# A change to a kernel

A Trainium2 kernel in Tile. Each change is traced through the code before it is run; then its result is given, and at the end why.

## The inputs

From the reference program:

~~~python
D_MODEL = 1024
BATCH = 1
SEQ = 1024
DEPTH = 1
DEC_BATCH = 8
DEC_SEQ = 1
PAST_LEN = 2048
PAGE_SIZE = 128
WINDOW = 128
ATT_BLOCK = 128
HEAD_DIM = 64
N_Q_HEADS = 8
N_KV_HEADS = 2
GQA_GROUP = N_Q_HEADS // N_KV_HEADS
ATT_WIDTH = N_Q_HEADS * HEAD_DIM
KV_WIDTH = N_KV_HEADS * HEAD_DIM
N_BUCKETS = 32
MAX_DISTANCE = WINDOW
M_HEADS = 4
M_DV = (D_MODEL // 2) // M_HEADS
M_DK = M_DV // 2
M_WIDTH = M_HEADS * M_DV
M_QK_WIDTH = M_HEADS * M_DK
MLSTM_CHUNK = 64
D_FF = -(-8 * D_MODEL // (3 * 256)) * 256
N_IN = ATT_WIDTH + 2 * KV_WIDTH + 2 * M_QK_WIDTH + 2 * M_WIDTH + 2 * M_HEADS + 2 * D_MODEL
EPS = 1e-6
NEG = -1e30
kernel_name = 'hybrid_swa_sink_mlstm_decoder_step'
_drawn_inputs = setup_inputs
def setup_inputs(seed: int = 0) -> dict:
    key = jax.random.key(seed)
    ks = jax.random.split(key, 24)
    f32 = jnp.float32
    def nrm(k, shape, scale):
        return scale * jax.random.normal(k, shape, f32)
    win_buf = min(WINDOW, PAST_LEN)
    b_if = jnp.stack([nrm(ks[9], (DEPTH, M_HEADS), 0.1),
                      jnp.linspace(3.0, 6.0, M_HEADS)[None, :] + nrm(ks[10], (DEPTH, M_HEADS), 0.1)], axis=1)
    return {
        'x_prompt': nrm(ks[0], (BATCH, SEQ, D_MODEL), 1.0),
        'x_sample': nrm(ks[1], (DEC_BATCH, DEC_SEQ, D_MODEL), 1.0),
        'cache_k_win': nrm(ks[2], (DEPTH, DEC_BATCH, win_buf, N_KV_HEADS, HEAD_DIM), 1.0),
        'cache_v_win': nrm(ks[3], (DEPTH, DEC_BATCH, win_buf, N_KV_HEADS, HEAD_DIM), 1.0),
        'state_mlstm_C': nrm(ks[4], (DEPTH, DEC_BATCH, M_HEADS, M_DV, M_DK), 0.1),
        'state_mlstm_n': nrm(ks[5], (DEPTH, DEC_BATCH, M_HEADS, M_DK), 0.1),
        'state_mlstm_m': nrm(ks[6], (DEPTH, DEC_BATCH, M_HEADS), 1.0),
        'rel_bias': nrm(ks[7], (N_BUCKETS, N_Q_HEADS), 0.1),
        'w_in': nrm(ks[8], (DEPTH, D_MODEL, N_IN), D_MODEL ** -0.5),
        'b_if': b_if,
        'sinks': nrm(ks[11], (DEPTH, N_Q_HEADS), 0.5),
        'g_attn_norm': 1.0 + nrm(ks[12], (DEPTH, D_MODEL), 0.05),
        'g_head': 1.0 + nrm(ks[13], (DEPTH, M_WIDTH), 0.05),
        'w_att_out': nrm(ks[14], (DEPTH, ATT_WIDTH, D_MODEL), ATT_WIDTH ** -0.5),
        'w_mlstm_out': nrm(ks[15], (DEPTH, M_WIDTH, D_MODEL), M_WIDTH ** -0.5),
        'w_out': nrm(ks[16], (DEPTH, D_MODEL, D_MODEL), D_MODEL ** -0.5),
        'g_ffn_norm': 1.0 + nrm(ks[17], (DEPTH, D_MODEL), 0.05),
        'w_gate': nrm(ks[18], (DEPTH, D_MODEL, D_FF), D_MODEL ** -0.5),
        'w_up': nrm(ks[19], (DEPTH, D_MODEL, D_FF), D_MODEL ** -0.5),
        'w_down': nrm(ks[20], (DEPTH, D_FF, D_MODEL), D_FF ** -0.5),
        'g_final': 1.0 + nrm(ks[21], (D_MODEL,), 0.05),
    }
def setup_inputs(seed=0):
    import zlib
    import numpy as np
    out = dict(_drawn_inputs(seed))
    spreads = {}
    factors = {'rel_bias': 7.089, 'sinks': 8.0, 'g_head': 3.493}
    for name, (base, spread) in spreads.items():
        noise = np.random.default_rng([zlib.crc32(name.encode()), seed]).standard_normal(out[name].shape)
        drawn = base * np.exp(spread * noise) if base else spread * noise
        out[name] = __import__('jax').numpy.asarray(drawn.astype(out[name].dtype))
    for name, factor in factors.items():
        out[name] = (out[name] * factor).astype(out[name].dtype)
    return out
~~~

## The kernel

This version passes the check below. Parts that the changes do not touch are left out, as marked.

~~~python
# ... lines 1 to 3 stand in the diff
import concourse.bass as bass
import concourse.tile as tile
from concourse import mybir
from concourse._compat import with_exitstack
F32 = mybir.dt.float32
F32R = mybir.dt.float32r
BF16 = mybir.dt.bfloat16
AF = mybir.ActivationFunctionType
ALU = mybir.AluOpType
AX = mybir.AxisListType
PSUM = bass.MemoryType.PSUM
DRAM = bass.MemoryType.DRAM
P = 128
D = 1024
NP = 1024
NS = 8
NT = NP + NS
CW = 344
NCH = 3
CHUNKS = (0, 344), (344, 688), (688, 1032)
KD = D // P
NB = NP // P
# ... lines 26 to 34 stand in the diff
MS = (11, 2, 6)
AS = (6, 4, 2, 1, 2, 1)
ROWS = 8
PER_M = 4.85
Z_OFF = [0, 1, 2, 2, 3, 4, 0]
LAST = (4, 5)
WARM = (17, 3, 3, 4)
START = 4
PER_A = 2.7
AHEAD = 1
LEAD = 1
A_OFF = [0, 2, 3]
EVERY = (2, 2)
ET = mybir.EngineType
IN_ORDER = (ET.PE, ET.SP, ET.Pool)
C_Q, C_K, C_V, C_MQ, C_MK, C_MV, C_O, C_I, C_GA, C_GM = (
# ... lines 51 to 73 left out
def decoder_step(ctx, tc, x_prompt, x_sample, cache_k, cache_v, st_c, st_n, st_m, rel_bias, w_in, b_if, sinks,
# ... lines 75 to 81 left out
    hp = early.enter_context(tc.tile_pool(name="hp", bufs=4, side="right"))
# ... lines 83 to 89 left out
    dp = ctx.enter_context(tc.tile_pool(name="dp", bufs=1, space=DRAM))
    def U(name, dt=F32, shape=None):
        return up.tile(shape or [P, NT], dt, tag="u", name=name)
    def T(name, shape, dt=F32):
        return tp.tile(shape, dt, tag="t", name=name)
    def S(name, shape, bufs=None):
        return mp.tile(shape, F32, tag="s_" + name, name=name, **({"bufs": bufs} if bufs else {}))
# ... lines 97 to 102 left out
    def tt(eng, out, a, b, op):
        return eng.tensor_tensor(out=out, in0=a, in1=b, op=op)
# ... lines 105 to 109 left out
    ident, maskT, ones, grp4 = (cst[:, i * 128:(i + 1) * 128] for i in range(4))
# ... lines 111 to 116 left out
    gbc = U("gbc", shape=[P, D])
# ... lines 118 to 122 left out
        for _ in range(n):
            pe.matmul(wps, wz[:, 0:P], wz, start=True, stop=True)
    keep_warm(WARM[0])
    def x_load(t):
        xt = U(f"x{t}", shape=[P, D])
        sp.dma_start(xt[0:rows[t], :], x_tok[t])
        xs.append(xt)
    class Slice:
        def __init__(self, name, nk, srcs, width=P):
            self.name, self.nk, self.srcs, self.width = name, nk, srcs, width
# ... lines 133 to 135 left out
        def load(self):
            self.st = U("ws_" + self.name, shape=[P, 8 * P]) if self.own else wp.tile([P, 8 * P], F32, tag="ws", name="ws_" + self.name)
            for dst, src in self.srcs:
                sp.dma_start(dst(self.view(self.st)), src)
        def parts(self):
            if self.own:
                return [U(n + self.name, F32R, [P, 8 * P]) for n in ("wh_", "wl_")]
            return [wp.tile([P, 8 * P], F32R, tag=n, name=n + "_" + self.name) for n in ("wh", "wl")]
        def split(self):
            hi, lo = self.parts()
            n = self.nk * self.width
            m = 1 if n < 1024 else 2
            for i in range(m):
                ns = slice(i * n // m, (i + 1) * n // m)
                split(hi[:, ns], lo[:, ns], self.st[:, ns])
            self.w = self.view(hi), self.view(lo)
# ... lines 152 to 154 left out
    def gemm(ps, w, rhs, cs, tick=None):
# ... lines 156 to 163 left out
        for k in range(n):
            hh, hl = rhs[k]
            passes = [(w[1], hh), (w[0], hl), (w[0], hh)]
            for i, (a, b) in enumerate(passes):
# ... lines 168 to 170 left out
    def split(hi, lo, src):
        act.activation(hi, src, AF.Copy)
        tt(dve, lo, src, hi.bitcast(F32), ALU.subtract)
    wi = w_in[0]
    def head_slice(base, name):
        return wcols(wi, 0, KD, base, name)
    def q_slice(i):
        def src(kv):
            a = C_Q + kv * 256 + i * 64
            return wi[:, a:a + 64].rearrange("(k p) c -> p k c", p=P)
        return Slice(f"q{i}", KD, [(lambda t: t[:, :, 0:64], src(0)), (lambda t: t[:, :, 64:128], src(1))])
    class GateSlice(Slice):
        def __init__(self):
            Slice.__init__(self, "if", KD, [(whole, wi[:, C_I:C_I + 8].rearrange("(k p) c -> p k c", p=P))], width=8)
        def split(self):
            big, hi = self.parts()
            pool.memset(big.bitcast(F32), 0.0)
            split(hi[:, 0:64], hi[:, 64:128], self.st[:, 0:64])
            big = big.rearrange("p (k c) -> p k c", c=P)
            for q in range(4):
                pool.tensor_copy(big[:, :, 32 * q:32 * q + 4],
                                hi[:, 64 * (q // 2):64 * (q // 2) + 64].rearrange("p (k c) -> p k c", c=8)[:, :, 4 * (q % 2):4 * (q % 2) + 4].bitcast(F32))
            self.w = (big,)
    def att_slice(j):
        def src(kv):
            return w_att[0][kv * 256:kv * 256 + 256, j * P:(j + 1) * P].rearrange("(i d) c -> d i c", d=64)
        return Slice(f"wa{j}", 4, [(lambda t: t[0:64], src(0)), (lambda t: t[64:128], src(1))])
    class Side:
        def __init__(self):
            self.gens = []
        def add(self, *g):
            self.gens.extend(g)
        def step(self, n):
            while n > 0 and self.gens:
# ... lines 205 to 207 left out
                except StopIteration:
                    self.gens.pop(0)
        def drain(self):
            self.step(1 << 30)
    side = Side()
    mark = []
    line = set()
    def main_line(f, *a):
        n = len(nc.cur_bb.bb.instructions)
        f(*a)
        line.update(range(n, len(nc.cur_bb.bb.instructions)))
    class Tile:
        def __init__(self, prods, evac, per=0.0, before=None, pre=None, mm=None, after=None):
            self.prods, self.evac, self.per, self.before, self.pre, self.mm, self.after = prods, evac, per, before, pre, mm, after
    acc = [0.0]
    def start(tiles):
# ... lines 224 to 246 left out
        sl[0].split()
        norm_c(2, v2)
        sl[1].split()
        loads.pop(0).load()
        loads.pop(0).load()
        side.add(skewed([(t,) for t in range(3, NB + 1)], [norm_a, norm_b, norm_t, norm_c], [0, 1, 2, 3]), small_loads())
        return sl, loads, splits
    def run(tiles, jobs, sl, loads, splits):
        last = {}
        for n, (t, c) in enumerate(jobs):
            last[t] = n
        started = set()
        for n, (t, c) in enumerate(jobs):
# ... lines 260 to 267 left out
            def tick():
                acc[0] += rate
                if acc[0] >= 1.0 - 1e-9:
                    acc[0] -= 1.0
                    side.step(1)
            pss = []
            for i, (w, rhs) in enumerate(tile_.prods):
# ... lines 275 to 279 left out
                pss.append(ps)
                if last[t] == n and splits and not w.own:
                    main_line(splits.pop(0).split)
                    if loads:
                        loads.pop(0).load()
            main_line(tile_.evac, c, *pss)
            if tile_.after:
                tile_.after()
            if n + 2 < FIRST and len(sl) > FIRST and not mark:
                sl[n + 2].split()
            if n + 1 == START and not mark:
                mark.append(len(nc.cur_bb.bb.instructions))
    def call(f, *a):
        f(*a)
        yield
    def rstd(v):
        dve.tensor_scalar(v, v, 1.0 / D, EPS, op0=ALU.mult, op1=ALU.add)
        tt(pool, v, v, nhalf[0:v.shape[0], 0:v.shape[1]], ALU.pow)
    hhw = [hp.tile([P, 4, NT], F32R, tag="h", name=f"hh{g}") for g in range(2)]
    hlw = [hp.tile([P, 4, NT], F32R, tag="h", name=f"hl{g}") for g in range(2)]
    h = [(hhw[k // 4][:, k % 4, :], hlw[k // 4][:, k % 4, :]) for k in range(KD)]
    tiles, jobs = [], []
    def norm_a(t):
        n = rows[t]
        ss = S("xss", [P, 1], 4)
        jk = T(f"xq{t}", [P, D], BF16)
        act.activation(jk[0:n, :], xs[t][0:n, :], AF.Square, accum_out=ss[0:n, :])
        rstd(ss[0:n, :])
        xs[t] = (xs[t], ss)
    def norm_b(t, _=None):
# ... lines 310 to 312 left out
    def norm_t(t, _=None):
# ... lines 314 to 316 left out
        for g in range(2):
# ... lines 318 to 321 left out
            vs.append(v)
        return vs
    def norm_c(t, vs):
        ts_ = slice(t * P, t * P + rows[t])
        for g in range(2):
            split(hhw[g][:, :, ts_], hlw[g][:, :, ts_], vs[g])
    gcol = kp.tile([P, 12], F32, name="gcol")
    def gcol_job():
# ... lines 330 to 332 left out
        yield
# ... lines 334 to 336 left out
    ra, rb_, rc, rd_, re_, rw = (U("row" + n) for n in "abcdew")
    igr, lfr, rst, br, mr = ra, rb_, rc, rd_, re_
    def if_evac(c, ps):
        cs = slice(*CHUNKS[c])
        n = cs.stop - cs.start
        t = T(f"ifb{c}", [P, n])
# ... lines 343 to 346 left out
    mq = [U(f"mq{j}") for j in range(2)]
    mk = [U(f"mk{j}") for j in range(2)]
    mv = [U(f"mv{j}") for j in range(4)]
    def gate_rows():
# ... lines 351 to 356 left out
        dve.scalar_tensor_tensor(out=e[q4, :], in0=w1[q4, :], scalar=-1.0, in1=e[q4, :], op0=ALU.add, op1=ALU.subtract)
        act.activation(w1[q4, :], l1[q4, :], AF.Exp, scale=-1.0)
        tt(dve, e[q4, :], e[q4, :], w1[q4, :], ALU.mult)
        tt(dve, l1[q4, :], l1[q4, :], e[q4, :], ALU.subtract)
        dve.scalar_tensor_tensor(out=lfr[0:4, :], in0=z[q4, :], scalar=0.0, in1=l1[q4, :], op0=ALU.min, op1=ALU.subtract)
# ... lines 362 to 370 left out
        tt(dve, bm[h4, 0:NP], br[h4, 0:NP], mr[h4, 0:NP], ALU.subtract)
        tt(dve, rw[h4, 0:NP], igr[h4, 0:NP], br[h4, 0:NP], ALU.subtract)
# ... lines 373 to 395 left out
        yield
# ... lines 397 to 408 left out
        yield d_bm, decc, cols, gs, d_int
# ... lines 410 to 472 left out
        ps = ps_a(f"mu{c}")
# ... lines 474 to 485 left out
    def mlstm_c(c, st):
# ... lines 487 to 491 left out
        sq = S("msq", [P, 4])
# ... lines 493 to 516 left out
    def mlstm_sample():
# ... lines 518 to 532 left out
        dg = dp.tile([2, NS, 4], F32, name="dg")
# ... lines 534 to 551 left out
        t1 = U("st1", shape=[P, 1024])
# ... lines 553 to 557 left out
        for _ in range(MS[0]):
            yield
        w = S("sw", [P, 4], 1)
        main_line(tt, dve, w[:, 0:1], g[:, 2:3], g[:, 1:2], ALU.add)
        tt(dve, w[:, 1:2], w[:, 0:1], g[:, 0:1], ALU.max)
        sp.dma_start(s_m[0].rearrange("b (h o) -> (b h) o", o=1), w[:, 1:2].rearrange("(g u) o -> g u o", u=4)[:, 0, :])
        tt(dve, w[:, 0:1], w[:, 0:1], w[:, 1:2], ALU.subtract)
        tt(dve, w[:, 2:3], g[:, 0:1], w[:, 1:2], ALU.subtract)
        dve.tensor_scalar(w[:, 3:4], w[:, 1:2], -1.0, None, op0=ALU.mult)
        act.activation(w, w, AF.Exp)
        main_line(lambda: dve.tensor_scalar(k, k, w[:, 2:3], None, op0=ALU.mult))
        dve.scalar_tensor_tensor(out=n0, in0=n0, scalar=w[:, 0:1], in1=k, op0=ALU.mult, op1=ALU.add)
        sp.dma_start(s_n[0].rearrange("b h d -> (b h) d"), n0.rearrange("(g u) d -> g u d", u=4)[:, 0, :])
        yield
        num = S("snum", [P, 32], 1)
        b3 = [P, 16, 64]
        for i in range(2):
            t3 = t1.rearrange("p (v d) -> p v d", d=64)
            c3 = cs[i].rearrange("p (v d) -> p v d", d=64)
            tt(dve, t3, v[:, 16 * i:16 * i + 16].unsqueeze(2).to_broadcast(b3), k.unsqueeze(1).to_broadcast(b3), ALU.mult)
            dve.scalar_tensor_tensor(out=cs[i], in0=cs[i], scalar=w[:, 0:1], in1=t1, op0=ALU.mult, op1=ALU.add)
            sp.dma_start(so[:, i * 1024:(i + 1) * 1024], cs[i])
            yield
            tt(dve, t3, c3, q.unsqueeze(1).to_broadcast(b3), ALU.mult)
            dve.tensor_reduce(num[:, 16 * i:16 * i + 16], t3, axis=AX.X, op=ALU.add)
            yield
        den = S("sden", [P, 2], 1)
        qn = S("sqn", [P, 64], 1)
# ... lines 586 to 591 left out
        act.activation(v, num, AF.Square, accum_out=den[:, 1:2])
        for _ in range(MS[1]):
            yield
        ps = ps_t("sps")
# ... lines 596 to 599 left out
        hr = T("shr", [NS, 512])
# ... lines 601 to 603 left out
        for _ in range(MS[2]):
            yield
# ... lines 606 to 610 left out
    qT = [U(f"q{i}") for i in range(4)]
    kT = U("kT")
    vT = U("vT")
    biasp = [U(f"bias{kv}", shape=[P, 4, 256]) for kv in range(2)]
# ... lines 615 to 621 left out
    samp = S("sn", [P, 64], 1), S("sg", [P, 3], 1)
    def small_loads():
# ... lines 624 to 626 left out
        oh = T("oh", [33, 512])
        pool.dma_start(oh, c1)
        rows_in.append(oh)
# ... lines 630 to 638 left out
        yield
    def bias_tables():
# ... lines 641 to 644 left out
        ps = ps_t("bt")
        pe.matmul(ps[0:8, 0:384], rb, oh[:, 0:384], start=True, stop=True)
        trow = T("trow", [8, 384])
# ... lines 648 to 655 left out
        yield
# ... lines 657 to 660 left out
    vtok = U("vtok", shape=[P, NB, P])
    ka, kl = [], []
    def k_parts():
        ka.extend(U(f"ka{kv}", F32R) for kv in range(2))
        kl.extend(U(f"kl{kv}", F32R) for kv in range(2))
        t = slice(0, NP)
        for kv in range(2):
            src = slice(64 * kv, 64 * kv + 64)
            for o in range(2):
                act.activation(ka[kv][64 * o:64 * o + 64, t], kT[src, t], AF.Copy)
            for o in range(2):
                tt(dve, kl[kv][64 * o:64 * o + 64, t], kT[src, t], ka[kv][src, t].bitcast(F32), ALU.subtract)
    def v_tokens():
# ... lines 674 to 680 left out
        ps = ps_a("kt")
        pe.transpose(ps[:, 0:P], kT[:, NP - P:NP], ident)
        o = T("co", [P, P])
# ... lines 684 to 686 left out
    def q_parts(i, bp):
        z = T(f"az{i}_{bp}", [P, 2, 256], F32R)
        for kv in range(2):
            hs, ls = (slice(64 * o, 64 * o + 64) for o in (kv, 1 - kv))
            q = qT[i][hs, 2 * bp * P:(2 * bp + 2) * P]
            act.activation(z[hs, kv], q, AF.Copy)
            tt(dve, z[ls, kv], q, z[hs, kv].bitcast(F32), ALU.subtract)
        zq[i, bp] = z
    def attn_a(i, bp):
        prs = [T(f"ap{i}_{bp}_{kv}", [P, 2, 256]) for kv in range(2)]
        z = zq.pop((i, bp))
        pr = lambda n, nk: prs[n // 2][:, n % 2, 0:nk]
        mx = S("amx", [P, 4], 3)
# ... lines 700 to 716 left out
        nm = S("anm", [P, 4], 3)
        hv = lambda t: t.rearrange("p (kv i) -> p kv i", i=4)[:, :, i:i + 1].to_broadcast([P, 2, 2])
        v2 = lambda t: t.rearrange("p (kv u) -> p kv u", u=2)
        dve.scalar_tensor_tensor(out=v2(nm), in0=v2(mx), scalar=-1.0, in1=hv(nsink), op0=ALU.mult, op1=ALU.min)
        sm = S("asm", [P, 4], 3)
        es = S("aes", [P, 4], 3)
        tt(dve, v2(es), hv(sink), v2(nm), ALU.add)
        act.activation(es, es, AF.Exp)
        for n in range(4):
            nk = nks[n % 2]
            act.activation(pr(n, nk), pr(n, nk), AF.Exp, bias=nm[:, n:n + 1], accum_out=sm[:, n:n + 1])
# ... lines 728 to 733 left out
    def attn_c(i, bp, st):
        prs, nks = st
        pTs = []
        for u in range(2):
# ... lines 738 to 743 left out
            pT = T(f"apt{i}_{bp}_{u}", [P, 512])
# ... lines 745 to 750 left out
            pTs.append(pT)
# ... lines 752 to 764 left out
    def skewed(units, stages, offs):
        st = {}
        for t in range(len(units) + max(offs)):
            for o, f in zip(offs, stages):
                if 0 <= t - o < len(units):
                    u = units[t - o]
                    st[u] = f(*u, st[u]) if u in st else f(*u)
                    yield
    def among(main, sub, every):
        n = 0
        for _ in main:
# ... lines 776 to 778 left out
            yield
        yield from sub
    def attn_sample():
        sc = slice(NP, NT)
        ks = U("ks", shape=[P, NS, P])
        vs = U("vs", shape=[P, NS, P])
        sp.dma_start(ks[1:P, :, :], cache_k[0, :, 1:P].rearrange("b j k d -> j b (k d)"))
        sp.dma_start(vs[1:P, :, :], cache_v[0, :, 1:P].rearrange("b j k d -> j b (k d)"))
        ps = ps_t("snew")
        pe.transpose(ps[0:NS, 0:P], kT[:, sc], ident)
        pe.transpose(ps[0:NS, P:2 * P], vT[:, sc], ident)
        new = T("snewt", [NS, 2 * P])
        act.copy(new, ps[0:NS, 0:2 * P])
        pool.dma_start(ks[0:1, :, :], new[:, 0:P])
        pool.dma_start(vs[0:1, :, :], new[:, P:2 * P])
        for dst, src, o in ((s_kw, cache_k, 0), (s_vw, cache_v, P)):
            pool.dma_start(dst[0, :, 0:P - 1], src[0, :, 1:P])
            pool.dma_start(dst[0, :, P - 1].rearrange("b k d -> b (k d)"), new[:, o:o + P])
        for _ in range(AS[0]):
            yield
        kst = U("kst", shape=[P, NS, P])
        for g in range(2):
            ps = ps_t(f"kst{g}")
            for j in range(4):
                pe.transpose(ps[:, j * P:(j + 1) * P], ks[:, 4 * g + j, :], ident)
            act.copy(kst[:, 4 * g:4 * g + 4, :], ps.rearrange("p (b d) -> p b d", d=P))
        for _ in range(AS[1]):
            yield
        qb = S("qb", [P, NS, 8], 1)
# ... lines 808 to 811 left out
        for _ in range(AS[2]):
            yield
        ps = ps_t("ssT")
        for b in range(NS):
            pe.matmul(ps[:, 8 * b:8 * b + 8], kst[:, b, :], qb[:, b, :], start=True, stop=True)
        sT = S("sT", [P, 64], 1)
        act.copy(sT, ps[:, 0:64])
        for _ in range(AS[3]):
            yield
        ps = ps_t("ss")
        pe.transpose(ps[0:64, 0:P], sT, ident)
        pr = S("spr", [64, P], 1)
        c = S("sc4", [64, 4], 1)
# ... lines 825 to 827 left out
        tt(dve, c[:, 2:3], sinks_s, c[:, 0:1], ALU.subtract)
# ... lines 829 to 834 left out
        for _ in range(AS[4]):
            yield
        ps = ps_t("spt")
        pe.transpose(ps[:, 0:64], pr, ident[0:64, 0:64])
        pT = S("spT", [P, 64], 1)
        act.copy(pT, ps[:, 0:64])
        for _ in range(AS[5]):
            yield
        ps = ps_t("spv")
# ... lines 844 to 849 left out
    def w1(base, name):
        return wcols(wi, 0, KD, base, name)
    def plain(sl, dst, scale, per, before=None):
        def evac(c, ps):
            a, b = CHUNKS[c]
            act.activation(dst[:, a:b], ps[:, 0:b - a], AF.Copy, scale=scale)
        tiles.append(Tile([(sl, h)], evac, per, before))
    rows_out = []
    def rows_job():
        g = gate_rows()
        next(g)
        for _ in range(ROWS):
            yield
        main_line(lambda: rows_out.extend(next(g)))
        for c in range(AHEAD):
            ahead[c] = mlstm_z(c)
        yield
    tiles.append(Tile([(GateSlice(), h)], if_evac, 3))
    plain(w1(C_MQ, "mq0"), mq[0], 1.0, 5)
    plain(w1(C_MQ + P, "mq1"), mq[1], 1.0, 5)
    plain(w1(C_MK, "mk0"), mk[0], 0.125, 5)
    plain(w1(C_MK + P, "mk1"), mk[1], 0.125, 1.5, lambda: side.add(gcol_job(), bias_tables(), rows_job()))
    for j in range(4):
        plain(w1(C_MV + j * P, f"mv{j}"), mv[j], 1.0, 1)
    def mlstm_start():
        main = skewed([(c,) for c in range(NB)], [mlstm_z, mlstm_a, mlstm_b, mlstm_u, mlstm_c, mlstm_d, mlstm_w], Z_OFF)
        side.add(among(main, mlstm_sample(), EVERY[0]), call(mlstm_state_out), call(k_parts), *[call(q_parts, 0, n) for n in range(LEAD)])
    def attn_start():
        side.drain()
        v_tokens()
        main = skewed([(i, bp) for i in range(4) for bp in range(4)], [attn_a, attn_c, attn_d], A_OFF)
        side.add(among(main, attn_sample(), EVERY[1]))
# ... lines 882 to 888 left out
    def o_tile(j):
        def before():
            zo[j] = U(f"zo{j}")
# ... lines 892 to 902 left out
    tiles.extend(o_tile(j) for j in range(4))
    ym, ya, mixm, mixed = [], [], [None] * KD, []
    def pair_split(dst, src, gate=False):
        def pre(c):
            if c == 0:
                dst.extend((U(f"{src[0].name[:2]}h{j}", F32R), U(f"{src[0].name[:2]}l{j}", F32R)) for j in range(4))
            cs = slice(c * CW, (c + 1) * CW)
            for j in range(4):
                if gate and c:
                    main_line(lambda: act.activation(zo[j][:, cs], zo[j][:, cs], AF.Sigmoid))
                    head_gate(j, cs)
                split(dst[j][0][:, cs], dst[j][1][:, cs], src[j][:, cs])
        return pre
    def gm_tile(j):
        def before():
            mixm[j] = U(f"mixm{j}")
            if j == 0:
                side.drain()
        def evac(c, ps, ps2):
            cs = slice(c * CW, (c + 1) * CW)
            sg = S("sg1", [P, CW], 2)
            act.activation(sg, ps[:, 0:CW], AF.Sigmoid)
            tt(dve, mixm[j][:, cs], ps2[:, 0:CW], sg, ALU.mult)
        return Tile([(w1(C_GM + j * P, f"gm{j}"), h), (wcols(w_ml[0], 0, 4, j * P, f"wm{j}"), ym)], evac, 0, before, pair_split(ym, hm, True) if j == 0 else None)
    tiles.extend(gm_tile(j) for j in range(KD))
    def ga_tile(j):
        def before():
            if j == KD - 1:
                xr_load(0)
                xr_load(1)
        def evac(c, ps, ps2):
            cs = slice(c * CW, (c + 1) * CW)
            sg = S("sg1", [P, CW], 2)
# ... lines 936 to 941 stand in the diff
    XG = {}
    mixed = {}
    xr = {}
    ssq = {}
    pools = {}
    def V(name, dt=F32, shape=None):
        return pools["vp"].tile(shape or [P, 4, HB], dt, tag="v", name=name)
    def ps_d(name):
        return pools["pd"].tile([P, 2, 512], F32, tag="d", name=name)
    def cols_of(s, th):
        return slice(th * HT + s * HB, th * HT + (s + 1) * HB)
    def xr_load(q):
        cols_ = slice(q * 256, (q + 1) * 256)
        for i in range(0, NB, 2):
            t = T(f"xr{i}_{q}", [P, 2, 256])
            sp.dma_start(t, x_prompt[0, i * P:(i + 2) * P, cols_].rearrange("(u p) d -> p u d", p=P))
            xr[q, i], xr[q, i + 1] = t[:, 0], t[:, 1]
        t = T(f"xr{NB}_{q}", [P, 256])
# ... lines 960 to 962 left out
    def residual():
        for k in range(KD):
            if k % 4 == 0:
                for s in range(2):
                    for th in range(2):
                        X[s, th, k // 4] = U(f"x1_{s}{th}{k // 4}", shape=[P, 4, HB])
            q, o = k // 2, k % 2 * P
            for b0, pieces in PIECES:
                tps = ps_t(f"xr{b0}_{k}")
                for j in range(4):
                    pe.transpose(tps[:, j * P:(j + 1) * P], xr[q, b0 + j][:, o:o + P], ident)
                for c, a, b in pieces:
                    act.copy(X[c % 2, c // 2, k // 4][:, k % 4, a - c * HB:b - c * HB], tps[:, a - b0 * P:b - b0 * P])
                yield
            tps = ps_t(f"xr{NB}_{k}")
            pe.transpose(tps[:, 0:NS], xr[q, NB][0:NS, o:o + P], ident[0:NS, 0:NS])
            act.copy(X[1, 1, k // 4][:, k % 4, HB - NS:HB], tps[:, 0:NS])
# ... lines 980 to 1004 stand in the diff
        def before():
            if s == 0 and j == 0:
                wo_start()
# ... lines 1008 to 1020 stand in the diff
        def mm(w_, tick):
            ps = ps_d(f"wo{s}_{j}")
            for th in range(2):
                for k in range(KD):
                    hi, lo = (mixed[n, s, th, k // 4][:, k % 4, :] for n in "hl")
                    for i, (a, b) in enumerate(((w_.w[1], hi), (w_.w[0], lo), (w_.w[0], hi))):
                        pe.matmul(ps[:, th, 0:HB], a[:, k, :], b, start=(k == 0 and i == 0), stop=(k == KD - 1 and i == 2))
                    if k % 2:
# ... lines 1029 to 1049 stand in the diff
            for k in range(4):
                sp.dma_start(d_x1[4 * kh + k][:, cols_of(s, th)], X[s, th, kh][:, k, :])
    tiles.extend(wo_tile(s, j) for s in range(2) for j in range(KD))
    TB = {}
    BLK = ((0, P), (P, P), (2 * P, 2))
    def rr_sums(s, out):
        ps = ps_t(f"rs{s}")
# ... lines 1057 to 1063 stand in the diff
            dve.tensor_scalar(v(r, q)[:, :, sl], v(ps, q)[:, :, sl], 1.0 / D, EPS, op0=ALU.mult, op1=ALU.add)
        tt(pool, r, r, nhalf6, ALU.pow)
        out.append(r)
    def rr_diag(s, th, r):
        dg = T(f"dg{s}{th}", [P, HB])
        for i, (o, n) in enumerate(BLK):
            dve.tensor_scalar(dg[0:n, o:o + n], ident[0:n, 0:n], r[0:n, 3 * th + i:3 * th + i + 1], None, op0=ALU.mult)
        return dg
    def rr_rows(s, th, dg):
        ps = ps_t(f"rr{s}{th}")
        for o, n in BLK:
            pe.matmul(ps[:, o:o + n], ones[0:n, :], dg[0:n, o:o + n], start=True, stop=True)
        return ps
    nhalf6 = kp.tile([P, 6], F32, name="nhalf6")
    dve.memset(nhalf6, -0.5)
# ... lines 1079 to 1112 stand in the diff
        yield
        yield
        yield
        rows_ = []
# ... lines 1117 to 1128 stand in the diff
    sums = {}
    def raw_load(m):
        r = []
        for w, n in ((w_gate, "g"), (w_up, "u")):
            src = w[0][:, m * P:(m + 1) * P].rearrange("(k p) c -> p k c", p=P)
            t = wp.tile([P, 8 * P], F32, tag="ws", name=f"ra{n}{m}") if m % 2 else U(f"ra{n}{m}", shape=[P, 8 * P])
            v = t.rearrange("p (k c) -> p k c", c=P)
            sp.dma_start(v, src)
            r.append(t)
        raws[m] = r
    def op_tile(m, n):
        nm = f"op{n}_{m}"
        if n in (0, 2):
            return wp.tile([P, 8 * P], F32R, tag="wh", name=nm)
# ... lines 1143 to 1175 stand in the diff
    def visit(m, sets, hooks, uu=None):
        s0, s1 = sets[0], sets[-1] + 1
        n2 = s1 - s0
        if uu is None:
            uu = U(f"uu{m}", shape=[P, 2, 2, HB])
        box = {}
        def small(name):
            return T(f"{name}{m}_{s0}", [P, n2, HB])
        def view(t):
            return t[:, s0:s1, 0:HB]
        def product(n, bank, first, last):
            if bank not in box:
                box[bank] = ps_d(f"{bank}{m}_{s0}")
            ps = box[bank]
            o = opsA[m, n]
            for s in sets:
                hi, lo = TB[s, n]
                for k in range(4):
                    for i, (a, b) in enumerate(((o[:, 1, k], hi), (o[:, 0, k], lo), (o[:, 0, k], hi))):
                        pe.matmul(ps[:, s, 0:HB], a, b[:, k, :], start=(first and k == 0 and i == 0), stop=(k == 3 and i == 2), skip_group_check=not first)
# ... lines 1196 to 1204 left out
        def e3():
            box["V"] = small("V")
            tt(dve, box["V"], view(box["c"]), box["U2"], ALU.add)
        def e4():
            tt(dve, uu[:, 1, s0:s1], view(box["d"]), box["V"], ALU.add)
        def e5():
            s2 = box["s2"] = small("s2")
            tt(dve, s2, view(box["e"]), box["V"], ALU.add)
            act.activation(s2, s2, AF.Silu)
        def e6():
            u1, u2 = uu[:, 0, s0:s1], uu[:, 1, s0:s1]
            tt(dve, u1, view(box["d"]), box["U2"], ALU.add)
            tt(dve, u2, u2, box["s2"], ALU.mult)
            tt(dve, u1, u1, box["s1"], ALU.mult)
        steps = ((0, "a", True, False, e0), (1, "b", True, True, e1), (2, "a", False, True, e2), (3, "c", True, True, e3),
                 (4, "d", True, False, e4), (5, "e", True, True, e5), (6, "d", False, True, e6))
        for i, (n, bank, first, last, ev) in enumerate(steps):
            product(n, bank, first, last)
            for hk in hooks.get(i, ()):
# ... lines 1224 to 1234 stand in the diff
        else:
            kept[m] = hi, lo
    def ahead_hooks(m):
        hk = {}
        if m:
            add_hooks(hk, 0, lambda: main_line(prep, m, (6,)))
        if m + 2 < NM:
            add_hooks(hk, 1, lambda: raw_load(m + 2))
# ... lines 1243 to 1272 stand in the diff
                add_hooks(hk, 4, lambda: main_line(down_q[0].split))
                add_hooks(hk, 5, lambda: main_line(down_q[1].split))
# ... lines 1275 to 1281 stand in the diff
        m0, nm = PARTS[p]
        if m0 + i in kept:
            acs[p][i] = kept[m0 + i]
            return
        mk = (lambda n: V(n, F32R, [P, NT])) if i < 4 else (lambda n: U(n, F32R))
        t = []
        for q in range(2):
            t.append(mk(f"a{'hl'[q]}{m0 + i}"))
            sp.dma_start(t[q].bitcast(F32), d_u[m0 + i][q])
        acs[p][i] = tuple(t)
    def x1_load(j):
        x1[j] = U(f"x1_{j}")
        sp.dma_start(x1[j], d_x1[j])
    def down_tile(p, j):
        m0, nm = PARTS[p]
        def before():
            if p == 0 and j == 0:
                for i in range(4, nm):
                    u_load(0, i)
            if p == 0 and j + 2 < KD:
                x1_load(j + 2)
            if p + 1 < len(PARTS) and 1 <= j <= PARTS[p + 1][1]:
# ... lines 1304 to 1307 left out
        return Tile([(wcols(w_down[0], m0 * P, nm, j * P, f"wd{m0}_{j}"), acs[p])], evac, 0, before)
    downs = [down_tile(p, j) for p in range(len(PARTS) - 1) for j in range(KD)]
    tail = [wcols(w_down[0], PARTS[-1][0] * P, PARTS[-1][1], g * 512, f"wl{g}", 512) for g in range(2)]
    down_q = [t.prods[0][0] for t in downs] + tail
    jobs.extend((t, c) for c in range(NCH) for t in range(FIRST))
    jobs.extend((t, c) for t in range(FIRST, len(tiles)) for c in range(1 if tiles[t].mm else NCH))
# ... lines 1314 to 1321 left out
    gf = U("gf", shape=[P, D])
# ... lines 1323 to 1325 left out
    def fin_half(t, g):
        n = rows[t]
        if g == 0:
            fin[t] = U(f"yo{t}", shape=[P, D]), S("fss", [P, 3], 3), [], len(fin)
        ot, ss, pss, pos = fin[t]
        ps = (ps_a, ps_t)[pos % 2](f"yt{t}_{g}")
# ... lines 1332 to 1334 left out
        act.activation(ot[0:n, g * 512:(g + 1) * 512], ps[0:n, :], AF.Square, accum_out=ss[0:n, g:g + 1])
        pss.append(ps)
# ... lines 1337 to 1341 left out
    def fin_out(t):
# ... lines 1343 to 1346 left out
        act.activation(ot[0:n, 512:D], pss[1][0:n, :], AF.Copy, scale=ss[0:n, 2:3])
# ... lines 1348 to 1354 left out
    def fin_last(t):
# ... lines 1356 to 1359 left out
        act.activation(ot[0:n, 512:D], ot[0:n, 512:D], AF.Copy, scale=ss[0:n, 2:3])
# ... lines 1361 to 1363 left out
    def fin_late():
        if late:
            fin_out(late.pop())
    def finish(toks):
        for t in toks:
            fin_half(t, 0)
            yield
# ... lines 1371 to 1373 left out
            late.append(t)
            yield
    def fl_job(j, a, wid):
        cs = slice(a, a + wid)
        hi, lo = tail[j // 4].w
        js = slice((j % 4) * P, (j % 4 + 1) * P)
        ps = ps_g(f"fl{j}_{a}")
        gemm(ps, (hi[:, :, js], lo[:, :, js]), acs[len(PARTS) - 1], cs)
        tt(dve, x1[j][:, cs], ps[:, 0:wid], x1[j][:, cs], ALU.add)
    def fl_tail():
        for a, wid, toks in ((0, 512, (0, 1, 2, 3)), (768, 264, (8, 6, 7)), (512, 256, LAST)):
            for j in range(KD):
                fl_job(j, a, wid)
                if a == 512 and j == 5:
                    side.drain()
                elif a == 512 and j > 5:
                    fin_half(toks[j - 6], 0)
                else:
                    side.step(1)
            if a != 512:
                side.add(finish(toks))
        fin_late()
        main_line(last_rows, *toks)
# ... lines 1397 to 1408 left out
    side.drain()
    order = {}
    for n, i in enumerate(nc.cur_bb.bb.instructions):
# ... lines 1412 to 1424 left out
def kernel(**inputs):
    import numpy as _np
    import concourse.bacc as _bacc
    import concourse.tile as _tile
    from concourse import mybir as _mybir
    from concourse.bass_utils import run_bass_kernel_spmd as _run
# ... lines 1431 to 1434 left out
    for name in _INS:
        a = _np.ascontiguousarray(inputs[name])
        arrays[f"in_{name}_dram"] = a
        args.append(nc.dram_tensor(f"in_{name}_dram", a.shape, _mybir.dt.from_np(a.dtype), kind="ExternalInput").ap())
    for i, (shape, dtype) in enumerate(_OUTS):
        dt = _mybir.dt.from_np(_np.dtype(dtype))
        args.append(nc.dram_tensor(f"out_{i}_dram", shape, dt, kind="ExternalOutput").ap())
# ... lines 1442 to 1445 left out
~~~

## The check

Each version is built for the chip and then run in the instruction-level simulator with its race detector on. The run must end, and the outputs must be finite and agree with the reference within bounds. A version can fail by a data race, a semaphore race, a deadlock, NaN or inf, wrong values, a read of memory that it has not written, or a refusal by the build. The simulator fills memory that was never written with NaN and refuses most reads of bytes that still belong to an earlier tile. Tile gives a tile its slot at its first write; tiles of one tag take their slots in the order in which the code first writes them, while other ready work may be reordered; a deadlock over slots is found when the kernel is built.

## Change 1, to the kernel above

~~~diff
--- before.py
+++ after.py
@@ -1,3 +1,4 @@
+import itertools
 import math
 from contextlib import ExitStack
 import numpy as np
@@ -26,9 +27,9 @@
 DFF = 2816
 NEG = -1e30
 EPS = 1e-6
-PARTS = ((16, 6), (0, 5), (5, 5), (10, 4), (14, 2))
+PARTS = ((14, 6), (0, 5), (5, 5), (10, 4), (20, 2))
 NM = DFF // P
-EARLY_OPS = {4: (4, 6), 6: (0, 1, 5), 7: (2, 3)}
+EARLY_OPS = {2: (4, 6), 3: (5,), 6: (0, 1), 7: (2, 3)}
 HB = 258
 HT = NT // 2
 FIRST = 4
@@ -936,6 +937,8 @@
             act.activation(sg, ps[:, 0:CW], AF.Sigmoid)
             tt(dve, sg, ps2[:, 0:CW], sg, ALU.mult)
             tt(dve, mixm[j][:, cs], mixm[j][:, cs], sg, ALU.add)
+            if j == KD - 1 and c < 2:
+                mix_split(0, 0, range(KD - 1) if c == 0 else [KD - 1])
         return Tile([(w1(C_GA + j * P, f"ga{j}"), h), (att_slice(j), ya)], evac, 0, before, pair_split(ya, yat) if j == 0 else None)
     tiles.extend(ga_tile(j) for j in range(KD))
     X = {}
@@ -980,25 +983,29 @@
             if k in (1, 3):
                 xr_load(q + 2)
             yield
-    def mix_split(s):
+    def mix_split(s, th, ks):
         for kh in range(2):
-            for th in range(2):
-                for n in "hl":
-                    mixed[n, s, th, kh] = V(f"m{n}{s}{th}{kh}", F32R)
+            for n in "hl":
+                if (n, s, th, kh) not in mixed:
+                    nm = f"m{n}{s}{th}{kh}"
+                    mixed[n, s, th, kh] = U(nm, F32R, [P, 4, HB]) if (s, th) == (0, 0) else V(nm, F32R)
+        for k in ks:
+            hi, lo = (mixed[n, s, th, k // 4][:, k % 4, :] for n in "hl")
+            split(hi, lo, mixm[k][:, cols_of(s, th)])
+    def mix_rest():
         for th in range(2):
-            for k in range(KD):
-                hi, lo = (mixed[n, s, th, k // 4][:, k % 4, :] for n in "hl")
-                split(hi, lo, mixm[k][:, cols_of(s, th)])
-            yield
+            for k in range(0, KD, 4):
+                mix_split(1, th, range(k, k + 4))
+                yield
     d_x1 = [dp.tile([P, NT], F32, name=f"d_x1_{j}") for j in range(KD)]
     def wo_start():
         early.close()
         banks.close()
         pools["vp"] = ctx.enter_context(tc.tile_pool(name="vp", bufs=16, side="right", reuse_waits="tile"))
         pools["pd"] = stage3.enter_context(tc.tile_pool(name="pd", bufs=3, space=PSUM, reuse_waits="tile"))
-        for _ in mix_split(0):
-            pass
-        side.add(residual(), mix_split(1))
+        main_line(mix_split, 0, 1, range(KD))
+        res = residual()
+        side.add(itertools.islice(res, 6), mix_rest(), res)
     stage3 = ExitStack()
     def wo_tile(s, j):
         w = wcols(w_out[0], 0, KD, j * P, f"wo{s}_{j}")
@@ -1008,13 +1015,14 @@
                 side.step(2)
             if s == 1 and j == 0:
                 side.drain()
+            if s == 1 and j == 1:
                 side.add(norm2(0))
             if j == 0:
                 ssq[s] = T(f"ssq{s}", [P, 2, HB])
             if j % 4 == 0:
                 for th in range(2):
                     XG[s, th, j // 4] = U(f"xg{s}{th}{j // 4}", shape=[P, 4, HB])
-            if s == 1 and j == 2:
+            if s == 0 and j == 7:
                 raw_load(0)
             if s == 1 and j == 6:
                 raw_load(1)
@@ -1029,21 +1037,24 @@
                         tick()
             return ps
         def evac(c, ps):
+            sq = []
             for th in range(2):
                 x = X[s, th, j // 4][:, j % 4, :]
                 tt(dve, x, ps[:, th, 0:HB], x, ALU.add)
+                sq.append(ssq[s][:, th] if j == 0 else T(f"sq{s}{j}{th}", [P, HB]))
+                act.activation(sq[th], x, AF.Square)
                 act.activation(XG[s, th, j // 4][:, j % 4, :], x, AF.Copy, scale=gcol[:, j:j + 1])
-                if j == 0:
-                    act.activation(ssq[s][:, th], x, AF.Square)
-                else:
-                    sq = T(f"sq{s}{j}{th}", [P, HB])
-                    act.activation(sq, x, AF.Square)
-                    tt(dve, ssq[s][:, th], ssq[s][:, th], sq, ALU.add)
+            if j == KD - 1:
+                ssq[s] = ssq[s], sq
+            elif j:
+                for th in range(2):
+                    tt(dve, ssq[s][:, th], ssq[s][:, th], sq[th], ALU.add)
         def after():
             if j % 4 == 3 and (s, j) != (1, KD - 1):
                 x1_store(s, j // 4)
             if s == 1 and j in EARLY_OPS:
                 main_line(prep, 0, EARLY_OPS[j])
+                main_line(prep_rest)
         return Tile([(w, [None] * KD)], evac, 6, before, None, mm, after)
     def x1_store(s, kh):
         for th in range(2):
@@ -1057,7 +1068,9 @@
         r = S("rrs", [P, 6], 2)
         for th in range(2):
             for i, (o, n) in enumerate(BLK):
-                pe.matmul(ps[0:n, 3 * th + i:3 * th + i + 1], ssq[s][:, th, o:o + n], ones[:, 0:1], start=True, stop=True)
+                sums_, last_ = ssq[s]
+                for q, t in enumerate((sums_[:, th], last_[th])):
+                    pe.matmul(ps[0:n, 3 * th + i:3 * th + i + 1], t[:, o:o + n], ones[:, 0:1], start=(q == 0), stop=(q == 1))
         dve.memset(r, 1.0)
         v = lambda t, n: t[0:n, 0:6].rearrange("p (a b) -> p a b", b=3)
         for sl, q in ((slice(0, 2), P), (slice(2, 3), 2)):
@@ -1079,34 +1092,29 @@
     def f_gen(s, th, kh, ps):
         x = XG[s, th, kh]
         tt(dve, x, x, ps[:, 0:HB].unsqueeze(1).to_broadcast([P, 4, HB]), ALU.mult)
-    def t_split(s, n, src):
-        mk = V if n < 4 else (lambda a, dt: U(a, dt, [P, 4, HB]))
-        hi, lo = mk(f"Th{n}_{s}", F32R), mk(f"Tl{n}_{s}", F32R)
-        split(hi, lo, src)
-        TB[s, n] = hi, lo
-    def t_gen(s):
-        b11, b12, b21, b22 = XG[s, 0, 0], XG[s, 1, 0], XG[s, 0, 1], XG[s, 1, 1]
-        t2 = []
-        def j0():
-            t_split(s, 0, b11)
-        def j1():
-            tt(dve, b11, b12, b11, ALU.subtract)
-            t2.append(U(f"t2_{s}", shape=[P, 4, HB]))
-            tt(dve, t2[0], b22, b11, ALU.subtract)
-            t_split(s, 1, t2[0])
-        def j2():
-            t_split(s, 2, b21)
-        def j3():
-            t_split(s, 3, b11)
-        def j4():
-            tt(dve, b12, b22, b12, ALU.subtract)
-            t_split(s, 4, b12)
-        def j5():
-            t_split(s, 5, b22)
-        def j6():
-            tt(dve, b21, b21, t2[0], ALU.subtract)
-            t_split(s, 6, b21)
-        return j0, j1, j2, j3, j4, j5, j6
+    class Blocks:
+        def __init__(self, s):
+            self.s = s
+            self.b11, self.b12, self.b21, self.b22 = XG[s, 0, 0], XG[s, 1, 0], XG[s, 0, 1], XG[s, 1, 1]
+        def t1(self):
+            tt(dve, self.b11, self.b12, self.b11, ALU.subtract)
+        def t2(self):
+            self.t2_ = U(f"t2_{self.s}", shape=[P, 4, HB])
+            tt(dve, self.t2_, self.b22, self.b11, ALU.subtract)
+        def t3(self):
+            tt(dve, self.b12, self.b22, self.b12, ALU.subtract)
+        def t4(self):
+            tt(dve, self.b21, self.b21, self.t2_, ALU.subtract)
+        def src(self, n):
+            return (self.b11, None, self.b21, self.b11, self.b12, self.b22, self.b21)[n] if n != 1 else self.t2_
+        def hi(self, n):
+            mk = V if n < 4 else (lambda a, dt: U(a, dt, [P, 4, HB]))
+            t = mk(f"Th{n}_{self.s}", F32R)
+            TB[self.s, n] = t, mk(f"Tl{n}_{self.s}", F32R)
+            act.activation(t, self.src(n), AF.Copy)
+        def lo(self, n):
+            hi, lo = TB[self.s, n]
+            tt(dve, lo, self.src(n), hi.bitcast(F32), ALU.subtract)
     def norm2(s):
         r = []
         rr_sums(s, r)
@@ -1117,12 +1125,14 @@
         for th in range(2):
             rows_.append(rr_rows(s, th, rr_diag(s, th, r[0])))
             yield
-        for kh in range(2):
-            for th in range(2):
-                f_gen(s, th, kh, rows_[th])
-            yield
-        for g in t_gen(s):
-            g()
+        B = Blocks(s)
+        f = lambda th, kh: f_gen(s, th, kh, rows_[th])
+        for steps in ((lambda: f(0, 0), lambda: B.hi(0), lambda: f(1, 0)), (lambda: B.lo(0), B.t1, lambda: B.hi(3)),
+                      (lambda: f(1, 1), B.t2, lambda: B.hi(1)), (lambda: f(0, 1), lambda: B.hi(2), lambda: B.lo(3)),
+                      (lambda: B.lo(1), B.t3, lambda: B.hi(4)), (lambda: B.lo(2), B.t4, lambda: B.hi(5)),
+                      (lambda: B.lo(4), lambda: B.hi(6)), (lambda: B.lo(5), lambda: B.lo(6))):
+            for g in steps:
+                g()
             yield
     raws = {}
     opsA = {}
@@ -1143,33 +1153,31 @@
         if n in (1, 3):
             return wp.tile([P, 8 * P], F32R, tag="wl", name=nm)
         return U(nm, F32R, [P, 8 * P])
+    pend = []
+    def weight_sum(m, i):
+        if (m, i) not in sums:
+            g, u = raws[m]
+            a11, a12, a21, a22 = g[:, 0:512], g[:, 512:1024], u[:, 0:512], u[:, 512:1024]
+            a, b, op = {1: (lambda: a21, lambda: a22, ALU.add), 2: (lambda: weight_sum(m, 1), lambda: a11, ALU.subtract),
+                        3: (lambda: a11, lambda: a21, ALU.subtract), 4: (lambda: a12, lambda: weight_sum(m, 2), ALU.subtract)}[i]
+            a, b = a(), b()
+            sums[m, i] = T(f"S{i}_{m}", [P, 512])
+            tt(dve, sums[m, i], a, b, op)
+        return sums[m, i]
+    def prep_rest():
+        while pend:
+            lo, src, hi = pend.pop(0)
+            tt(dve, lo, src, hi.bitcast(F32), ALU.subtract)
     def prep(m, ns):
         g, u = raws[m]
-        a11, a12, a21, a22 = g[:, 0:512], g[:, 512:1024], u[:, 0:512], u[:, 512:1024]
         for n in ns:
-            def new(i):
-                sums[m, i] = T(f"S{i}_{m}", [P, 512])
-                return sums[m, i]
-            if n == 0:
-                src = a11
-            elif n == 1:
-                tt(dve, new(1), a21, a22, ALU.add)
-                src = new(2)
-                tt(dve, src, sums[m, 1], a11, ALU.subtract)
-            elif n == 2:
-                src = a12
-            elif n == 3:
-                src = sums[m, 1]
-            elif n == 4:
-                src = new(3)
-                tt(dve, src, a11, a21, ALU.subtract)
-            elif n == 5:
-                src = new(4)
-                tt(dve, src, a12, sums[m, 2], ALU.subtract)
-            else:
-                src = a22
+            src = (g[:, 0:512], None, g[:, 512:1024], None, None, None, u[:, 512:1024])[n]
+            if src is None:
+                src = weight_sum(m, {1: 2, 3: 1, 4: 3, 5: 4}[n])
             o = op_tile(m, n)
-            split(o[:, 0:512], o[:, 512:1024], src)
+            act.activation(o[:, 0:512], src, AF.Copy)
+            prep_rest()
+            pend.append((o[:, 512:1024], src, o[:, 0:512]))
             opsA[m, n] = o.rearrange("p (q k c) -> p q k c", q=2, c=P)
     d_u = {m: dp.tile([2, P, NT], F32, name=f"d_u{m}") for m in range(NM - 2)}
     kept = {}
@@ -1224,11 +1232,14 @@
                 hk()
             main_line(ev)
         return uu
-    def u_out(m, uu):
+    def u_hi(m, uu):
         flat = uu.rearrange("p a b c -> p (a b c)")
         hi = U(f"uh{m}", F32R)
-        lo = flat.bitcast(F32R) if m in d_u else U(f"ul{m}", F32R)
-        main_line(split, hi, lo, flat)
+        kept[m] = hi, flat.bitcast(F32R) if m in d_u else U(f"ul{m}", F32R), flat
+        main_line(lambda: act.activation(hi, flat, AF.Copy))
+    def u_lo(m):
+        hi, lo, flat = kept.pop(m)
+        main_line(tt, dve, lo, flat, hi.bitcast(F32), ALU.subtract)
         if m in d_u:
             pool.dma_start(d_u[m][0], hi.bitcast(F32))
             pool.dma_start(d_u[m][1], lo.bitcast(F32))
@@ -1243,30 +1254,39 @@
         if m + 1 < NM:
             for i in range(1, 7):
                 add_hooks(hk, i, lambda i=i: main_line(prep, m + 1, (i - 1,)))
+        else:
+            add_hooks(hk, 1, lambda: main_line(prep_rest))
         return hk
     def add_hooks(h, i, *f):
         h[i] = h.get(i, []) + list(f)
     def ffn_up():
         side.drain()
         r, dg, rows_ = [], [], []
-        tg = t_gen(1)
+        B = Blocks(1)
         hk = {}
-        add_hooks(hk, 0, lambda: main_line(rr_sums, 1, r))
-        add_hooks(hk, 2, lambda: main_line(lambda: dg.extend(rr_diag(1, th, r[0]) for th in range(2))), lambda: x1_store(1, 1))
-        add_hooks(hk, 3, lambda: rows_.extend(rr_rows(1, th, dg[th]) for th in range(2)), lambda: main_line(f_gen, 1, 0, 0, rows_[0]))
-        add_hooks(hk, 4, lambda: main_line(tg[0]), lambda: main_line(f_gen, 1, 1, 0, rows_[1]), lambda: main_line(f_gen, 1, 1, 1, rows_[1]))
-        add_hooks(hk, 5, lambda: main_line(tg[1]), lambda: main_line(f_gen, 1, 0, 1, rows_[0]))
-        add_hooks(hk, 6, lambda: main_line(tg[2]), lambda: main_line(tg[3]))
+        def hook(i, *f):
+            add_hooks(hk, i, *(lambda g=g: main_line(g) for g in f))
+        f = lambda th, kh: f_gen(1, th, kh, rows_[th])
+        hook(0, lambda: rr_sums(1, r))
+        hook(1, lambda: dg.extend(rr_diag(1, th, r[0]) for th in range(2)), lambda: x1_store(1, 1))
+        hook(2, lambda: rows_.extend(rr_rows(1, th, dg[th]) for th in range(2)), lambda: f(0, 0), lambda: B.hi(0), lambda: f(1, 0),
+             lambda: B.lo(0))
+        hook(3, B.t1, lambda: f(1, 1))
+        hook(4, B.t2, lambda: B.hi(1), lambda: f(0, 1), lambda: B.hi(2))
+        hook(5, lambda: B.lo(1), lambda: B.hi(3), B.t3)
+        hook(6, lambda: B.lo(2), lambda: B.hi(4), lambda: B.lo(3))
         uu = visit(0, (0,), hk)
         hk = {}
-        for i in range(3):
-            add_hooks(hk, i, lambda i=i: main_line(tg[4 + i]))
+        hook(0, lambda: B.lo(4), lambda: B.hi(5))
+        hook(1, B.t4, lambda: B.hi(6), lambda: B.lo(5))
+        hook(2, lambda: B.lo(6))
         for i, f in ahead_hooks(0).items():
             add_hooks(hk, i, *f)
         visit(0, (1,), hk, uu)
         for m in range(1, NM):
             hk = ahead_hooks(m)
-            add_hooks(hk, 0, lambda: u_out(m - 1, uu))
+            add_hooks(hk, 0, lambda: u_hi(m - 1, uu))
+            add_hooks(hk, 1, lambda: u_lo(m - 1))
             if m == NM - 1:
                 add_hooks(hk, 1, lambda: u_load(0, 0), lambda: down_q[0].load(), lambda: down_q[1].load(), lambda: u_load(0, 1))
                 add_hooks(hk, 3, lambda: u_load(0, 2), lambda: u_load(0, 3))
@@ -1275,7 +1295,9 @@
                 add_hooks(hk, 6, lambda: x1_load(0), lambda: down_q[2].load(), lambda: down_q[3].load(), lambda: x1_load(1))
             nxt = visit(m, (0, 1), hk)
             uu = nxt
-        u_out(NM - 1, uu)
+        main_line(prep_rest)
+        u_hi(NM - 1, uu)
+        u_lo(NM - 1)
     acs = [[None] * nm for _, nm in PARTS]
     x1 = [None] * KD
     def u_load(p, i):
~~~

### Trace

Step 1, hunks in order.
- `import itertools`.
- `PARTS` and `EARLY_OPS` are reordered.
- The ga evac calls `mix_split(0, 0, ...)`, which writes four tag "u" tiles.
- `mix_split` takes `th, ks`, and `mix_rest` serves s=1. `wo_start` interleaves `residual` through `islice`.
- `norm2(0)` moves to (1,1) and `raw_load(0)` to (0,7).
- The wo evac keeps the last squares apart, and `rr_sums` accumulates two matmuls per PSUM column.
- `Blocks` replaces `t_gen`, with hi and lo separated.
- `prep` defers lo through `pend`; `weight_sum` replaces `new`.
- `u_out` becomes `u_hi` and `u_lo`; the `ffn_up` hooks are rearranged.

Step 2, early mix split. Does it read mixm before it is written? At j=7, c=0 it handles k=0..6, which are complete from earlier tiles. At c=1 it handles k=7. `cols_of(0,0)` is columns 0..257, inside chunk 0 (0..343), and mixm[7] for chunk 0 was added one evac earlier. `mixed` is rebound to `{}` before any evac runs. The four tiles are [P,4,258] = 1032 elements, the size of a "u" slot. U demand at ga7 is mixm 8 + ya 8 + 4 new = 20. The ga0 split already needed mixm[0..7] from the gm tiles, ya 8 and yat 4, also 20, and yat is free by then. No new peak.

Step 3, V slots (16). s=0 th=1 takes 4 and s=1 takes 8, making 12. TB of s=0 takes 8 (n<4), of which 4 fit and 4 wait for the s=0 tiles, whose last readers are the wo (0,7) matmuls, ahead of `norm2(0)`. TB of s=1 takes 8 and waits for wo (1,7). 8+8=16 fits.

Step 4, residual order. Could a wo evac read X before residual writes it? `PIECES` is not printed; if it has two entries, each k gives three yields and `islice(res, 6)` covers k=0,1. Four mix yields follow, then the rest. The evac for (0,j) needs 3(j+1) steps, plus 4 from j=2. With `per` 6, each tile's mm gives about six steps and `step(2)` adds some: by evac 2 about 18 against 13, by evac 7 about 48 against 28. The exact rate line is left out, but the margin grows. Mixed s=1 is complete at the `side.drain()` in (1,0), before its mm.

Step 5, sums of squares. At j=0 Square writes `ssq[s][:, th]`; j=1..6 add; j=7 leaves `ssq[s] = ssq[s], sq`. `rr_sums(0)` comes from `norm2(0)` added at (1,1), after evac (0,7), and `rr_sums(1)` runs after evac (1,7). Both unpack a tuple. In PSUM each column opens with start at q=0 and is followed at once by q=1 with start false. The Trainium skill's PSUM page says start clears bits over the bank and quadrants, not data. The q=1 matmul finds its own column's bit just set and adds. The next column's start clears the bits of finished columns only. For the two-row block, q=0 and q=1 name the same partitions.

Step 6, Blocks for s=0. f(0,0), hi0, f(1,0); lo0, t1, hi3; f(1,1), t2, hi1; f(0,1), hi2, lo3; lo1, t3, hi4; lo2, t4, hi5; lo4, hi6; lo5, lo6. Is any source overwritten between hi and lo? b11 changes at t1, after lo0. b12 changes at t3, after t1 used it. b21 changes at t4, after lo2. t2_ is only read. Values match the removed j0..j6. ffn_up's `side.drain()` finishes these before visit 0.

Step 7, Blocks for s=1. Hook 2 gives f00, hi0, f10, lo0; hook 3 t1, f11; hook 4 t2, hi1, f01, hi2; hook 5 lo1, hi3, t3; hook 6 lo2, hi4, lo3. Visit (1,) then has lo4, hi5 at hook 0, t4, hi6, lo5 at 1, and lo6 at 2. t4 follows lo2. Product 4 comes after hook 0, and products 5 and 6 after hooks 1 and 2. `for i, f in ahead_hooks(0).items()` rebinds `f`, which the first hooks look up late. Those hooks have already run inside `uu = visit(0, (0,), hk)`, and the later ones name only `B`. `hook` reads the rebound `hk`, as wanted.

Step 8, weight prep. S1=a21+a22, S2=S1-a11, S3=a11-a21, S4=a12-S2; the map {1:2,3:1,4:3,5:4} matches the old branches. Is a lo half read before its flush? (m+1,0) is pushed at hook 1 and flushed at hook 2 of visit m. (m+1,5) is pushed at hook 6 and flushed by `prep(m+1,(6,))` at hook 0, before product 5. (m,6) is flushed at hook 1, before product 6. For m=21, hook 1 holds `prep_rest`. The early ops flush in each `after`. They cover 4,6,5,0,1,2,3, all seven, and raws[0] is loaded at (0,7), before (1,2).

Step 9, slot cycle at hook 1: `raw_load(m + 2)` is issued before the deferred read of raws[m]. If the load must wait for that slot, it waits for a DVE subtract whose inputs are the finished hi and raws[m], neither of which depends on the new load. No cycle.

Step 10, U count near (1,7): X 2, XG1 4, raws 2, ops 3 and Th/Tl 6 make 17, since t2 and XG0 have had their last reads. The `up` buffer count is left out. Step 2's moment already needs 20, and the steady visit before the change held 12 TB, two raws, about four ops, uu and uh, about 20. Nothing printed shows an overrun. The T tiles whose times change (two squares, four sums) are few, since the xr tiles are gone.

Step 11, up outputs. `u_hi` stores a triple in `kept`; `u_lo` pops it at hook 1 and either stores to d_u or keeps the pair. uu is overwritten in place only after hi reads it. `u_load(0, 0)` at m=21 is appended after `u_lo(20)` and asks for 14, which is not in kept. d_u[18] and d_u[19] are written by visits 19 and 20, before the down tiles load them, and Tile tracks the DRAM tiles. Part 4 is 20,21, taken from kept at p=3. The parts cover 0..21 once. Down-phase U is x1 8 + kept 4 + part-0 extras 4 + part-1 extras 2 = 18.

Step 12, weighing. No fault was found. The riskiest new access is the deferred lo half in `pend`, closed by `prep_rest()` in the next `prep` and at hook 1 of the last visit. Remaining risk is in the unseen slot counts and priority code. The forecast is a pass.

Verdict before the run: it passes the check (chance of passing: 86 in 100).

### Result

The version passed the check. It also gave the right result on a Trainium2 chip.

## Why change 1 passed

A near version read memory that it had not written, or went out of bounds:

~~~text
RuntimeError: Attempt to read data for sbuf tensor op6_21_12616 (id: 1155) accessed memory that's potentially conflicting with
  - uh19_12396 (line 93, id: 1138)
~~~

From that version to this one:

~~~diff
--- before.py
+++ after.py
@@ -1255,4 +1255,6 @@
             for i in range(1, 7):
                 add_hooks(hk, i, lambda i=i: main_line(prep, m + 1, (i - 1,)))
+        else:
+            add_hooks(hk, 1, lambda: main_line(prep_rest))
         return hk
     def add_hooks(h, i, *f):
~~~

The passing code defers each lo half. `prep` writes the hi half with `act.activation(o[:, 0:512], src, AF.Copy)` and appends the subtract to `pend`, so that subtract is issued only at the next `prep_rest()`. For m from 1 to 20, op 6 is prepared at hook 0 of visit m and flushed at hook 1 by `prep(m + 1, (0,))`, ahead of step 6, whose matmuls read `o[:, 1, k]`. Visit 21 has no next m, so no later `prep` runs in it. The `else` branch with `add_hooks(hk, 1, lambda: main_line(prep_rest))` supplies the missing flush after product 1, so products 2 to 5 still come between it and product 6.

Without that branch, the only flush left is the `main_line(prep_rest)` after the last visit, so the matmuls that read the lo half are issued before the subtract that writes it. Op 6 is a `U` tile, given its slot by the hi write. Its lo half then still holds bytes of the slot's earlier tile. The message names exactly this: a read of `op6_21` conflicting with `uh19`, also a `U` tile. Which matmul raised it is not printed; likely the first of product 6, which reads the lo half first.

The deciding rule is the stated check: most reads of bytes that still belong to an earlier tile are refused, and this one was. The order of write and read comes from the code.

The trace in hindsight. The forecast was right. Step 8 decided it: it followed `pend` to the end, noted that (m,6) is flushed at hook 1 before product 6, and singled out m=21, where "hook 1 holds `prep_rest`". Step 12 named the same access as the riskiest. Step 4 rested on a guess about `PIECES` and the unseen rate line, step 10 on an unseen `up` buffer count. The build and the passing run settle both for this version: no slot deadlock or lack of space was found, and the values agreed. They also bear out step 9's finding that hook 1 makes no slot cycle.

To carry over. When a write is deferred to a queue that the next call flushes, follow the last item of the last iteration, and find a flush issued before its first reader rather than merely one before the end.
